# A change to a kernel

A Trainium2 kernel in Tile. Each change is traced through the code before it is run; then its result is given, and at the end why.

## The inputs

From the reference program:

~~~python
D_MODEL = 1024
BATCH = 1
SEQ = 256
DEPTH = 1
N_META = 16
DN_HEADS = 4
DN_HEAD_DIM = 128
DN_WIDTH = DN_HEADS * DN_HEAD_DIM
DN_CONV = 4
DN_CHUNK = 64
SB_HEADS = 8
SB_HEAD_DIM = 64
SB_WIDTH = SB_HEADS * SB_HEAD_DIM
SB_BLOCK = 128
N_BRANCH = 2
IN_COLS = 4 * DN_WIDTH + 2 * DN_HEADS + 3 * SB_WIDTH + N_BRANCH * D_MODEL
SPLIT_POINTS = [3 * DN_WIDTH, 4 * DN_WIDTH, 4 * DN_WIDTH + DN_HEADS, 4 * DN_WIDTH + 2 * DN_HEADS,
                4 * DN_WIDTH + 2 * DN_HEADS + 3 * SB_WIDTH]
COL_DN_V0 = 2 * DN_WIDTH
COL_SB_V0 = 4 * DN_WIDTH + 2 * DN_HEADS + 2 * SB_WIDTH
N_GROUPS = 4
EXPERTS_PER_GROUP = 8
TOP_K_IN_GROUP = 2
EXPERT_FF = 256
DEEPNORM_ALPHA = (2.0 * DEPTH) ** 0.25
DEEPNORM_BETA = (8.0 * DEPTH) ** -0.25
LN_EPS = 1e-5
RMS_EPS = 1e-6
kernel_name = "hybrid_gdn_stickbreak_hiermoe_block"
~~~

The reference program's inputs, by name, type and shape:

~~~text
x: float32 [1, 256, 1024]
meta_tokens: float32 [16, 1024]
ln_emb_g: float32 [1024]
ln_emb_b: float32 [1024]
w_in: float32 [1, 1024, 5640]
b_gate: float32 [1, 2, 1024]
dn_conv_w: float32 [1, 4, 1536]
dn_a_log: float32 [1, 4]
dn_dt_bias: float32 [1, 4]
dn_norm_g: float32 [1, 128]
w_branch_dn: float32 [1, 512, 1024]
w_branch_sb: float32 [1, 512, 1024]
w_out: float32 [1, 1024, 1024]
ln1_g: float32 [1, 1024]
ln1_b: float32 [1, 1024]
router_group_w: float32 [1, 1024, 4]
router_group_b: float32 [1, 4]
router_expert_w: float32 [1, 4, 1024, 8]
router_expert_b: float32 [1, 4, 8]
expert_w_gate: float32 [1, 4, 8, 1024, 256]
expert_w_up: float32 [1, 4, 8, 1024, 256]
expert_w_down: float32 [1, 4, 8, 256, 1024]
ln2_g: float32 [1, 1024]
ln2_b: float32 [1, 1024]
~~~

## The kernel

This version passes the check below. Parts that the changes do not touch are left out, as marked.

~~~python
from contextlib import ExitStack
import concourse.bass as bass
import concourse.tile as tile
from concourse import mybir
from concourse._compat import with_exitstack
F32 = mybir.dt.float32
F32R = mybir.dt.float32r
BF16 = mybir.dt.bfloat16
I32 = mybir.dt.int32
U32 = mybir.dt.uint32
AF = mybir.ActivationFunctionType
ALU = mybir.AluOpType
AX = mybir.AxisListType
PSUM = bass.MemoryType.PSUM
P = 128
D = 1024
KT = 8
NM = 16
NT = 256
L = NM + NT
HD = 4
HS = 8
NG = 4
EG = 8
NE = NG * EG
FF = 256
CAP = 64
NSLOT = 2 * NT
EXU = 11
EXL = 2
EXD = 2
NB = 4
ND = 2
POOLQ = (5, 7, 9, 11, 13, 15)
WB = 3
WR = 3
DVE_SUB = (6, 8, 10)
OVJ = 13
NW1 = 10
NW2 = 12
LN_EPS = 1e-5
RMS_EPS = 1e-6
ALPHA = 2.0 ** 0.25
NEG = -1.0e30
def f32(ap):
    return ap.bitcast(F32)
def bc(ap, shape):
    return ap.broadcast_to(shape)
def weave(fill, *chains):
    done = [0.0] * len(chains)
    live = [True] * len(chains)
    for _ in fill:
        for i, (g, n) in enumerate(chains):
            done[i] += n
            while live[i] and done[i] >= 1.0:
                done[i] -= 1.0
                live[i] = next(g, "end") != "end"
def drain(g):
    for _ in g:
        pass
@with_exitstack
def block_kernel(ctx: ExitStack, tc: tile.TileContext, io, out, dbg=None):
    nc = tc.nc
    V, A, G, T, S = nc.vector, nc.scalar, nc.gpsimd, nc.tensor, nc.sync
    ctx.enter_context(tc.manual_schedule(engines={mybir.EngineType.Pool}))
    A.preload_act_table_set("silu_and_others")
    const = ctx.enter_context(tc.tile_pool(name="const", bufs=1))
    psp_cm = tc.tile_pool(name="psp", bufs=1, space=PSUM)
    psp = psp_cm.__enter__()
    PB = {"acc": 2, "gd": 3, "sb": 3}
    def ps(tag, name):
        return psp.tile([P, 512], F32, tag=tag, bufs=PB[tag], name=name)
    def v4(t):
        return t.rearrange("p (h t) -> p h t", h=HD)
    late_cm = tc.tile_pool(name="late", bufs=1)
    lt = late_cm.__enter__()
    br_cm = tc.tile_pool(name="br", bufs=1)
    br = br_cm.__enter__()
    ht_cm = tc.tile_pool(name="ht", bufs=1)
    ht = ht_cm.__enter__()
    x0_cm = tc.tile_pool(name="x0", bufs=1)
    x0 = x0_cm.__enter__()
    xt = [x0.tile([P, D], F32, name=f"x{i}") for i in range(2)]
    xm = x0.tile([NM, D], F32, name="xm")
    rows = x0.tile([96, P], F32, name="rows")
# ... lines 86 to 93 left out
    NROW = 81
    wba = ht.tile([P, KT, 8], F32, name="wba")
    alog = ht.tile([P, HD], F32, name="alog")
    dtb = ht.tile([P, HD], F32, name="dtb")
    ident = const.tile([P, P], F32, name="ident")
    G.memset(ident, 0.0)
    G.affine_select(ident, ident, pattern=[[-1, P]], compare_op=ALU.not_equal, fill=1.0, base=0, channel_multiplier=1)
    one1 = const.tile([P, 1], F32, name="one1")
    V.memset(one1, 1.0)
    half = ht.tile([P, HD], F32, name="half")
    V.memset(half, 0.5)
    mhalf = const.tile([P, HD], F32, name="mhalf")
    V.memset(mhalf, -0.5)
    le = ht.tile([P, P], F32, name="le")
    G.memset(le, 1.0)
    G.affine_select(le, le, pattern=[[1, P]], compare_op=ALU.is_ge, fill=0.0, base=0, channel_multiplier=-1)
    gt = ht.tile([P, P], F32, name="gt")
    G.memset(gt, 1.0)
    G.affine_select(gt, gt, pattern=[[-1, P]], compare_op=ALU.is_gt, fill=0.0, base=0, channel_multiplier=1)
    ones = ht.tile([P, P], F32, name="ones")
    G.memset(ones, 1.0)
    def same(t, b, n):
        t = t.rearrange("p (r j) -> p r j", j=b)
        G.affine_select(t, t, pattern=[[-b, n // b], [0, b]], compare_op=ALU.is_ge, fill=0.0, base=0, channel_multiplier=1)
        G.affine_select(t, t, pattern=[[b, n // b], [0, b]], compare_op=ALU.is_ge, fill=0.0, base=b - 1, channel_multiplier=-1)
    lem = ht.tile([64, 64], F32, name="lem")
    G.tensor_copy(lem, le[:64, :64])
    same(lem, 16, 64)
    gtm = ht.tile([64, 64], F32, name="gtm")
    G.tensor_copy(gtm, gt[:64, :64])
    same(gtm, 16, 64)
    def norm_stats(xa, n, name):
        st = const.tile([P, 2, 6], F32, name=f"st_{name}", tag="st", bufs=3)
        for i in range(2):
            V.bn_stats(st[:n, i, :], xa[:n, i * 512:(i + 1) * 512])
        return row_stats(st, n, name)
    def row_stats(st, n, name):
        mv = const.tile([P, 2], F32, name=f"mv_{name}", tag="mv", bufs=8)
        V.bn_aggr(mv[:n], st[:n])
        r = const.tile([P, 1], F32, name=f"rs_{name}", tag="rs", bufs=8)
        G.tensor_scalar(r[:n], mv[:n, 1:2], LN_EPS, None, op0=ALU.add)
        G.tensor_tensor(r[:n], r[:n], mhalf[:n, :1], op=ALU.pow)
        return mv, r
    warm = x0.tile([P, 512], F32, name="warm")
# ... lines 138 to 148 left out
    cols = const.tile([P, NROW], F32, name="cols")
# ... lines 150 to 155 left out
    hTh = ht.tile([P, KT, L], F32R, name="hTh")
    hTl = ht.tile([P, KT, L], F32R, name="hTl")
    for k in range(KT):
# ... lines 159 to 161 left out
        hf = x0.tile([P, L], F32, name=f"hf{k}", tag="hf", bufs=3)
# ... lines 163 to 170 left out
    gs_cm = tc.tile_pool(name="gs", bufs=1, reuse_waits="tile")
    mx = gs_cm.__enter__()
    def load_split(src, name, pool=None, bufs=WB, sub=None):
        a, b = src.shape[1:]
        raw, wh, wl = (
            pl_.tile([P, 1024], dt, name=f"{n}_{name}", tag=n, bufs=bf).rearrange("p (a b) -> p a b", a=a)
            for n, dt, pl_, bf in (("wr", F32, lt, WR), ("wh", F32R, pool or lt, bufs), ("wl", F32R, pool or lt, bufs)))
        S.dma_start(raw, src)
        A.copy(wh, raw)
        (sub or V).tensor_sub(wl, raw, f32(wh))
        return wh, wl
    def mm3(pt, lh, ll, rh, rl, first, last):
        T.matmul(pt, lh, rh, start=first, stop=False)
        T.matmul(pt, lh, rl, start=False, stop=False)
        T.matmul(pt, ll, rh, start=False, stop=last)
    w_in = io["w_in"].rearrange("(k p) c -> p k c", p=P)
    todo, split = [], []
    def columns(c0, n, n0, use):
        todo.extend((c0 + j * P, n0, use, j) for j in range(n // P))
# ... lines 190 to 204 left out
    hsel = ht.tile([64, HD], F32, name="hsel")
    lt_ = ht.tile([P, P], F32, name="lt_")
    ltm = ht.tile([64, 64], F32, name="ltm")
    idb = const.tile([P, P], BF16, name="idb")
    ltb = const.tile([P, P], BF16, name="ltb")
    negu = ht.tile([P, P], BF16, name="negu")
    negm = ht.tile([P, P], BF16, name="negm")
    off = {b: ht.tile([P, P], F32, name=f"off{b}") for b in (4, 8, 16, 32, 64, 128)}
    n2 = ht.tile([P, P], F32, name="n2")
    def masks():
        G.memset(hsel, 1.0)
        G.affine_select(hsel, hsel, pattern=[[-16, HD]], compare_op=ALU.is_ge, fill=0.0, base=0, channel_multiplier=1)
        G.affine_select(hsel, hsel, pattern=[[16, HD]], compare_op=ALU.is_ge, fill=0.0, base=15, channel_multiplier=-1)
# ... lines 218 to 223 left out
        G.tensor_scalar(negu, gt, NEG, None, op0=ALU.mult)
# ... lines 225 to 235 left out
        G.affine_select(n2, n2, pattern=[[-1, P]], compare_op=ALU.not_equal, fill=1.0, base=0, channel_multiplier=1)
        yield
    qkv = mx.tile([P, 12, L], F32, name="qkv")
# ... lines 239 to 241 left out
    def conv_use(r):
        def use(pt, j):
            y = qkv[:, r + j, :]
            A.activation(y, pt[:, :L], AF.Identity, scale=ccol(3, r + j))
            for s in (1, 2, 3):
                V.scalar_tensor_tensor(y[:, s:], pt[:, :L - s], ccol(3 - s, r + j), y[:, s:], op0=ALU.mult, op1=ALU.add)
            A.activation(y, y, AF.Silu)
        return use
    zT = mx.tile([P, 4, NT], F32, name="zT")
    def z_use(pt, j):
        A.activation(zT[:, j, :], pt[:, NM:L], AF.Sigmoid)
        V.scalar_tensor_tensor(zT[:, j, :], pt[:, NM:L], ngcol, zT[:, j, :], op0=ALU.mult, op1=ALU.mult)
    odT = [br.tile([P, HD, NT], F32R, name=f"od{n}") for n in "hl"]
    sqT = mx.tile([P, 4, NT], F32, name="sqT")
    skT = mx.tile([P, 4, L], F32, name="skT")
    sv = [mx.tile([P, 512], F32, name=f"sv{i}") for i in range(2)]
    svm = [mx.tile([64, 512], F32, name=f"svm{i}") for i in range(2)]
    for t in svm:
        V.memset(t, 0.0)
    osT = [br.tile([P, 4, NT], F32R, name=f"os{n}") for n in "hl"]
    N0, N1 = NM + P, NM + 2 * P
    wms = [mx.tile([P, 64], F32, name=f"wm{i}") for i in range(2)]
    for w in wms:
        V.memset(w, 0.0)
    def sq_use(pt, j):
        A.copy(sqT[:, j, :], pt[:, NM:L])
    def sk_use(pt, j):
        A.copy(skT[:, j, :], pt[:, :L])
    def sv_use(pt, j):
        t = mx.tile([P, L], F32, name=f"svT{j}", tag="svT", bufs=2)
        A.copy(t, pt[:, :L])
        pt2 = ps("sb", f"psv{j}")
        for i, (n, c0) in enumerate(((P, NM), (P, NM + P), (NM, 0))):
            T.transpose(pt2[:n, i * P:(i + 1) * P], t[:, c0:c0 + n], ident)
        cs = slice(j * P, (j + 1) * P)
        for i in range(2):
            A.copy(sv[i][:, cs], pt2[:, i * P:(i + 1) * P])
            A.copy(svm[i][32 * i:32 * i + NM, cs], pt2[:NM, 2 * P:3 * P])
    gate = br.tile([P, 16, NT], F32, name="gate")
    def gate_use(pt, j):
        A.activation(gate[:, j, :], pt[:, NM:L], AF.Sigmoid, bias=bgcol(j))
# ... lines 283 to 295 left out
    wbh = mx.tile([P, KT, 8], F32R, name="wbh")
    wbl = mx.tile([P, KT, 8], F32R, name="wbl")
# ... lines 298 to 302 left out
    baT = mx.tile([8, 64 + NT], F32, name="baT")
# ... lines 304 to 309 left out
    bb = mx.tile([P, 9], F32, name="bb")
    aa = mx.tile([P, 9], F32, name="aa")
# ... lines 312 to 316 left out
    jm = mx.tile([64, 2, HD], F32, name="jm")
# ... lines 318 to 322 left out
    gg = mx.tile([P, 9], F32, name="gg")
    beta = mx.tile([P, 9], F32, name="beta")
    dec = mx.tile([P, 3, 8], F32, name="dec")
    decm = mx.tile([64, 1], F32, name="decm")
    nedec = mx.tile([P, 8], F32, name="nedec")
# ... lines 328 to 330 left out
    def gating():
        xin = mx.tile([P, 3, 9], F32, name="xin")
# ... lines 333 to 336 left out
        je = mx.tile([64, HD], F32, name="je")
# ... lines 338 to 343 left out
        zz = mx.tile([P, 9], F32, name="zz")
# ... lines 345 to 347 left out
        z2 = mx.tile([P, 9], F32, name="z2")
        V.tensor_mul(z2, zz, zz)
        poly = mx.tile([P, 9], F32, name="poly")
# ... lines 351 to 353 left out
        V.scalar_tensor_tensor(poly, poly, 1.0, zz, op0=ALU.add, op1=ALU.mult)
        V.tensor_scalar_mul(poly, poly, 2.0)
        V.scalar_tensor_tensor(poly, aa, 0.0, poly, op0=ALU.max, op1=ALU.add)
# ... lines 357 to 365 left out
    def invert(n, nh, mtf, name, box):
        bufs = 1 if n == 64 else 2
        def pst(nm):
            return ps("gd", f"{nm}{name}")[:n, :nh * n].rearrange("p (h t) -> p h t", h=nh)
        def level(b):
            mb = mx.tile([n, nh, n], F32R, name=f"mb{b}{name}", tag=f"mb{n}", bufs=2 * bufs)
            G.tensor_tensor(mb, mtf, bc(off[b][:n, None, :n], [n, nh, n]), op=ALU.mult)
            return mb
        pT = mx.tile([n, nh, n], F32R, name=f"pT{name}", tag=f"pT{n}", bufs=bufs)
        pN = mx.tile([n, nh, n], F32R, name=f"pN{name}", tag=f"pN{n}", bufs=bufs)
# ... lines 376 to 383 left out
        while b <= top:
# ... lines 385 to 388 left out
            xo = mx.tile([n, nh, n], F32R, name=f"xo{b}{name}", tag=f"xo{n}", bufs=bufs)
# ... lines 390 to 404 left out
        xo = mx.tile([n, nh, n], F32R, name=f"xo{name}", tag=f"xo{n}", bufs=bufs)
# ... lines 406 to 409 left out
        tT = mx.tile([n, nh, n], F32, name=f"tT{name}", tag=f"mb{n}", bufs=2 * bufs)
# ... lines 411 to 414 left out
    def junk():
        return mx.tile([P, P], F32, name="junk", tag="junk", bufs=2)
    def meta(box):
        kTm = mx.tile([P, 64], F32, name="kTm")
        vTm = mx.tile([P, 64], F32, name="vTm")
# ... lines 420 to 422 left out
        ssm = mx.tile([64, 1], F32, name="ssm")
        A.activation(junk()[:64], pk[:64, :P], AF.Square, accum_out=ssm)
        vsm = mx.tile([64, 1], F32, name="vsm")
        V.tensor_scalar_add(ssm, ssm, RMS_EPS)
        G.tensor_tensor(vsm, ssm, half[:64, :1], op=ALU.pow)
        sm = mx.tile([64, 1], F32, name="sm")
        V.reciprocal(sm, ssm)
        V.tensor_mul(sm, sm, beta[:64, 8:9])
        vscm = mx.tile([64, P], F32, name="vscm")
        coefm = mx.tile([64, 1], F32, name="coefm")
        V.tensor_mul(coefm, sm, decm)
        coef4 = mx.tile([64, HD], F32, name="coef4")
        V.tensor_scalar(coef4, hsel, coefm, None, op0=ALU.mult)
        kdm = mx.tile([64, HD, P], F32, name="kdm")
# ... lines 437 to 439 left out
        am = mx.tile([64, 64], F32, name="am")
# ... lines 441 to 444 left out
        em = mx.tile([64, 64], F32, name="em")
        A.activation(em, pd[:64, :64], AF.Exp)
        V.tensor_mul(em, em, ltm)
        mtfm = mx.tile([64, 1, 64], F32, name="mtfm")
# ... lines 449 to 460 left out
        vpm = mx.tile([64, P], F32, name="vpm")
# ... lines 462 to 465 left out
        St = mx.tile([P, HD, P], F32, name="St0", tag="St", bufs=2)
# ... lines 467 to 469 left out
    def local(c, box):
        tok = slice(NM + c * P, NM + (c + 1) * P)
        Aall = mx.tile([P, HD, P], F32, name=f"Aall{c}", tag="gtmp", bufs=2)
# ... lines 473 to 478 left out
        E = mx.tile([P, HD, P], F32, name=f"E{c}", tag="E", bufs=2)
        A.activation(E, pD, AF.Exp)
        Es = mx.tile([P, HD, P], F32, name=f"Es{c}", tag="gtmp", bufs=2)
# ... lines 482 to 486 left out
        ssk = mx.tile([P, HD], F32, name=f"ssk{c}")
# ... lines 488 to 490 left out
        if c == 0:
            kd = mx.tile([P, HD, P], F32, name=f"kd{c}")
            V.tensor_mul(kd, pk, bc(esuf(c)[:, :, None], [P, HD, P]))
        V.tensor_scalar_add(ssk, ssk, RMS_EPS)
        s = mx.tile([P, HD], F32, name=f"s{c}")
        V.reciprocal(s, ssk[:, :HD])
        V.tensor_mul(s, s, beta[:, 4 * c:4 * c + 4])
        vs = mx.tile([P, HD], F32, name=f"vs{c}")
# ... lines 499 to 503 left out
        mtf = mx.tile([P, HD, P], F32, name=f"mtf{c}", tag="mtf", bufs=2)
# ... lines 505 to 515 left out
        rq = mx.tile([P, HD], F32, name=f"rq{c}")
        for h in range(HD):
            A.activation(junk(), pq[:, h, :], AF.Square, accum_out=rq[:, h:h + 1])
        V.tensor_scalar(rq, rq, RMS_EPS, float(P), op0=ALU.add, op1=ALU.mult)
        G.tensor_tensor(rq, rq, mhalf, op=ALU.pow)
# ... lines 521 to 524 left out
        vsc = mx.tile([P, HD, P], F32, name=f"vsc{c}", tag="vsc", bufs=2)
# ... lines 526 to 532 left out
    def scan_state(c, st, box):
# ... lines 534 to 545 left out
        vt = mx.tile([P, HD, P], F32, name=f"vt{c}", tag="vt", bufs=1)
# ... lines 547 to 551 left out
        o = mx.tile([P, HD, P], F32, name=f"o{c}", tag="gtmp", bufs=2)
        for h in range(HD):
            A.activation(o[:, h, :], pqS[:, h, :], AF.Copy, scale=edec(c)[:, h:h + 1])
        if c == 0:
# ... lines 556 to 558 left out
            Sn = mx.tile([P, HD, P], F32, name=f"St{c + 1}", tag="St", bufs=2)
# ... lines 560 to 567 left out
        sso = mx.tile([P, HD], F32, name=f"sso{c}")
# ... lines 569 to 573 left out
        G.tensor_tensor(sso, sso, mhalf, op=ALU.pow)
# ... lines 575 to 581 left out
        of = mx.tile([P, HD, P], F32, name=f"of{c}", tag="gtmp", bufs=2)
# ... lines 583 to 588 left out
    def both(a, b):
        live = [a, b]
        while live:
            for g in list(live):
                if next(g, "end") == "end":
                    live.remove(g)
            yield
    def delta_net():
        st, boxes = [], ([], [])
        gating()
        yield
        m = meta(st)
        yield from both(both(local(0, boxes[0]), local(1, boxes[1])), m)
        for c in range(2):
            yield from scan_state(c, st, boxes[c])
    def stick_breaking():
        for j in range(4):
            po = ps("sb", f"po{j}")
            for e in range(2):
# ... lines 608 to 613 left out
                sg = mx.tile([P, N0 + N1], F32, name=f"sg{h}", tag="sg", bufs=3)
                kp = mx.tile([P, N0 + N1], F32, name=f"kp{h}", tag="kp", bufs=2)
# ... lines 616 to 629 left out
                wT = mx.tile([P, 3, P], F32, name=f"wT{h}", tag="wT", bufs=2)
                A.copy(wT.rearrange("p a b -> p (a b)"), pw[:, :3 * P])
                wTm = mx.tile([64, P], F32, name=f"wTm{h}", tag="wTm", bufs=2)
# ... lines 633 to 640 left out
            osf = mx.tile([P, NT], F32, name=f"osf{j}", tag="osf", bufs=2)
# ... lines 642 to 658 left out
    ex_cm = tc.tile_pool(name="ex", bufs=1, side="right", reuse_waits="tile")
    ex = ctx.enter_context(ex_cm)
    raw = {}
    units = []
    def unit(name):
        i = (len(units) - EXU - EXD) % (EXU + EXL) if len(units) >= EXU + EXD else EXL
        units.append(name)
        return (mp if i < EXL else ex).tile([P, 2048], F32, name=name, tag="ru", bufs=EXL if i < EXL else EXU)
    def load_pair(j):
        gu = {}
        for e in (2 * j, 2 * j + 1):
            for c in range(2):
                t = gu[e, c] = unit(f"gu{e}{c}").rearrange("p (a k f) -> p a k f", a=2, k=4)
                for i, nm in enumerate(("expert_w_gate", "expert_w_up")):
                    S.dma_start(t[:, i], io[nm][e].rearrange("(p k) f -> p k f", k=KT)[:, 4 * c:4 * c + 4, :])
        for e in (2 * j, 2 * j + 1):
            dn_ = unit(f"dn{e}").rearrange("p (r d) -> p r d", r=2)
            S.dma_start(dn_, io["expert_w_down"][e].rearrange("(p r) d -> p r d", r=2))
            raw[e] = ([gu[e, 0], gu[e, 1]], dn_)
    def load_rows(a, b):
        t = unit(a).rearrange("p (a d) -> p a d", a=2)
        for i, nm in enumerate((a, b)):
            S.dma_start(t[:, i, :], io[nm].partition_broadcast(P))
        return t[:, 0, :], t[:, 1, :]
    tl_cm = tc.tile_pool(name="tl", bufs=1, side="right", reuse_waits="tile")
    tl = tl_cm.__enter__()
    mgT = [tl.tile([P, KT, NT], F32R, name=f"mg{n}") for n in "hl"]
    wr = tl.tile([P, KT, NG + NE], F32, name="wr")
    wrs = const.tile([P, KT, NG + NE], F32, name="wrs")
    wrg = tl.tile([P, KT, NG], F32, name="wrg")
    wre = tl.tile([P, NG, KT, EG], F32, name="wre")
    bias = const.tile([P, NG + NE], F32, name="bias")
    g1, b1 = (const.tile([P, KT], F32, name=f"{n}1") for n in "gb")
# ... lines 692 to 707 left out
    wsum = const.tile([P, NG + NE], F32, name="wsum")
    V.tensor_copy(wsum, pws[:, :NG + NE])
    for f in range(0, KT, 2):
        ws = [(load_split(io[nm][:, f * P:(f + 2) * P].rearrange("(k p) c -> p k c", p=P), f"{nm}{f}"), o_)
              for nm, o_ in (("w_branch_dn", odT), ("w_branch_sb", osT))]
        for j in range(2):
# ... lines 714 to 720 left out
            t0 = tl.tile([P, NT], F32, name=f"m0{f + j}", tag="m0", bufs=2)
            t1 = tl.tile([P, NT], F32, name=f"m1{f + j}", tag="m1", bufs=2)
# ... lines 723 to 728 left out
    wo_cm = tc.tile_pool(name="wo", bufs=1, reuse_waits="tile")
    wo = wo_cm.__enter__()
    xr = [tl.tile([P, D], F32, name=f"xr{i}") for i in range(2)]
    gb = [tl.tile([P, D], F32, name=f"gb{i}", tag="gb", bufs=2) for i in range(2)]
# ... lines 733 to 738 left out
        G.tensor_tensor(xr[i], xr[i], gb[0], op=ALU.mult)
        G.tensor_tensor(xr[i], xr[i], gb[1], op=ALU.add)
    h1 = [const.tile([P, D], F32, name=f"h1_{i}") for i in range(2)]
    lg = const.tile([P, 2, NG + NE], F32, name="lg")
    hv = [h1[t].rearrange("p (q k) -> p k q", k=KT) for t in range(2)]
    norm = []
    def logits(t, h1T):
        for k4 in range(2):
            pt = ps("gd" if k4 else "sb", f"h1T{t}{k4}")
            for k in range(4):
                T.transpose(pt[:, k * P:(k + 1) * P], hv[t][:, 4 * k4 + k, :], ident)
            (V.tensor_copy, A.copy)[k4](h1T[:, 4 * k4:4 * k4 + 4, :], pt.rearrange("p (k t) -> p k t", k=4))
        plg = ps("gd", f"plg{t}")[:, :NG + NE]
        for k in range(KT):
            T.matmul(plg, h1T[:, k, :], wrs[:, k, :], start=k == 0, stop=k == KT - 1)
        mv, r = row_stats(st1[t], P, f"l1{t}")
        nmu, nmr = (const.tile([P, 1], F32, name=f"{n}{t}") for n in ("nmu", "nmr"))
        V.tensor_scalar_mul(nmu, mv[:, 0:1], -1.0)
        V.tensor_mul(nmr, nmu, r)
        V.scalar_tensor_tensor(lg[:, t], wsum, nmu, plg, op0=ALU.mult, op1=ALU.add)
        V.scalar_tensor_tensor(lg[:, t], lg[:, t], r, bias, op0=ALU.mult, op1=ALU.add)
        norm.append((r, nmr))
    st1 = [const.tile([P, 2, 6], F32, name=f"st1{i}") for i in range(2)]
    for n in range(2):
# ... lines 763 to 769 left out
        for t in range(2):
            ts_ = slice(t * P, (t + 1) * P)
            for k in range(KT):
                wh, wl = ws[k // 2]
                mm3(pts[t], mgT[0][:, k, ts_], mgT[1][:, k, ts_], wh[:, k % 2, :], wl[:, k % 2, :], k == 0, k == KT - 1)
            V.scalar_tensor_tensor(h1[t][:, ns], xr[t][:, ns], ALPHA, pts[t], op0=ALU.mult, op1=ALU.add)
            V.bn_stats(st1[t][:, n, :], h1[t][:, ns])
            if n and t == 0:
                logits(t, tl.tile([P, KT, P], F32, name=f"h1T{t}", tag="gb", bufs=2))
# ... lines 779 to 781 left out
    mo = ctx.enter_context(tc.tile_pool(name="mo", bufs=1, reuse_waits="tile"))
    rt_cm = tc.tile_pool(name="rt", bufs=1, reuse_waits="tile")
    rt = rt_cm.__enter__()
    xnh = rt.tile([P, 2, KT, P], F32R, name="xnh")
    xnl = rt.tile([P, 2, KT, P], F32R, name="xnl")
    desc = rt.tile([P, EG], F32, name="desc")
    G.iota(desc, [[-1, EG]], base=EG, channel_multiplier=0, allow_small_or_imprecise_dtypes=True)
    oneb = rt.tile([P, P], BF16, name="oneb")
    G.memset(oneb, 1.0)
    iot = rt.tile([P, NSLOT], F32, name="iot")
    G.iota(iot, [[1, NSLOT]], base=0, channel_multiplier=0, allow_small_or_imprecise_dtypes=True)
    ready = {}
    def split_q(e, q, sub):
        wh, wl = (mo.tile([P, 1024], F32R, name=f"{n}{e}{q}", tag=n, bufs=NB).rearrange("p (a k f) -> p a k f", k=2, a=2) for n in ("wh", "wl"))
        src = raw[e][0][q // 2][:, :, 2 * (q % 2):2 * (q % 2) + 2, :]
        A.copy(wh, src)
        sub.tensor_sub(wl, src, f32(wh))
        ready[e, q] = wh, wl
    quarters = iter([(e, q) for e in range(NE) for q in range(4)])
    def split_next(n, sub):
        for _ in range(n):
            e, q = next(quarters, (NE, 0))
            if e < NE:
                split_q(e, q, G if 4 * e + q in POOLQ else sub)
    ln1 = [mo.tile([P, D], F32, name=f"{n}1r", tag=t_, bufs=ND) for n, t_ in (("g", "dh"), ("b", "dl"))]
    for v, nm in zip(ln1, ("ln1_g", "ln1_b")):
        S.dma_start(v, io[nm].partition_broadcast(P))
    split_next(2, G)
    logits(1, mo.tile([P, KT, P], F32, name="h1T1", tag="xs", bufs=1))
    psp_cm.__exit__(None, None, None)
    psm = ctx.enter_context(tc.tile_pool(name="psm", bufs=1, space=PSUM, reuse_waits="tile"))
    def pm(tag, name):
        return psm.tile([P, 512], F32, tag=tag, bufs=2 if tag == "g" else 1, name=name)
    for t in range(2):
        r, nmr = norm[t]
        A.activation(h1[t], h1[t], AF.Identity, bias=nmr, scale=r)
        A.copy(xnh[:, t], hv[t])
        G.tensor_sub(xnl[:, t], hv[t], f32(xnh[:, t]))
    split_next(NB - 2, G)
    for t in range(2):
        for v, op in zip(ln1, (ALU.mult, ALU.add)):
            G.tensor_tensor(h1[t], h1[t], v, op=op)
    smod = mo.tile([P, 1], F32, name="smod")
    G.iota(smod[:CAP], [[0, 1]], base=0, channel_multiplier=1, allow_small_or_imprecise_dtypes=True)
    G.iota(smod[CAP:], [[0, 1]], base=0, channel_multiplier=1, allow_small_or_imprecise_dtypes=True)
    gl = lg[:, :, :NG]
    def warm_up(src, n, name):
        pwm = pm("g", name)
        for _ in range(n):
            T.matmul(pwm[:src.shape[1], :P], src, ident, start=True, stop=True)
    warm_up(lg.rearrange("p t c -> p (t c)"), NW1, "pwm1")
    def r2(name, n=1):
        return rt.tile([P, 2, n], F32, name=name)
    def argmax(x, n, name):
        m, a, b, o = r2(f"{name}m"), r2(f"{name}a", n), r2(f"{name}b"), r2(f"{name}o", n)
        V.tensor_reduce(m, x, axis=AX.X, op=ALU.max)
        V.tensor_tensor(a, x, bc(m, [P, 2, n]), op=ALU.is_equal)
        V.tensor_mul(a, a, bc(desc[:, None, :n], [P, 2, n]))
        V.tensor_reduce(b, a, axis=AX.X, op=ALU.max)
        V.tensor_tensor(o, a, bc(b, [P, 2, n]), op=ALU.is_equal)
        return m, o
    gm, og = argmax(gl, NG, "g")
    ogx = bc(og[:, :, :, None], [P, 2, NG, EG])
    sl4 = rt.tile([P, 2, NG, EG], F32, name="sl4")
    V.tensor_mul(sl4, lg[:, :, NG:].rearrange("p t (g e) -> p t g e", g=NG), ogx)
# ... lines 847 to 849 left out
    V.scalar_tensor_tensor(s8, o1, NEG, s8, op0=ALU.mult, op1=ALU.add)
    m2, o2 = argmax(s8, EG, "b")
    AA, CW = [], []
    for i, o_ in enumerate((o1, o2)):
        a = rt.tile([P, 2, NG, EG], F32, name=f"as{i}")
        V.tensor_mul(a, ogx, bc(o_[:, :, None, :], [P, 2, NG, EG]))
        AA.append(a.rearrange("p t g e -> p t (g e)"))
    asb = rt.tile([P, 2, NE], BF16, name="asb")
# ... lines 858 to 864 left out
    rkc = rt.tile([P, 3, NE], F32, name="rkc")
# ... lines 866 to 868 left out
    offs = rt.tile([P, NE], F32, name="offs")
    V.tensor_tensor_scan(offs, bc(one1, [P, NE]), cnt, 0.0, op0=ALU.mult, op1=ALU.add)
    V.tensor_sub(offs, offs, cnt)
    pos = rt.tile([P, 2, NE], F32, name="pos")
    V.tensor_add(pos, rk, bc(offs[:, None, :], [P, 2, NE]))
    psel = []
    for i in range(2):
        q, b = rt.tile([P, 2, NE], F32, name=f"q{i}"), r2(f"po{i}")
        V.tensor_mul(q, pos, AA[i])
        V.tensor_reduce(b, q, axis=AX.X, op=ALU.add)
        psel.append(b)
    xp = ctx.enter_context(tc.tile_pool(name="xp", bufs=1, side="right", reuse_waits="tile"))
    XS = xp.tile([P, KT, NSLOT + CAP], F32, name="XS")
    XA = xp.tile([P, KT, 2 * CAP], F32, name="XA")
    S2 = rt.tile([P, 2, NSLOT], F32R, name="S2")
    S1 = [S2[:, t, :] for t in range(2)]
    px = {}
    def gather(c, k, tag):
        pt = px[c, k] = pm(tag, f"px{c}{k}").rearrange("p (k s) -> p k s", k=2)
        for i in range(2):
            for t in range(2):
                s_ = S1[t][:, c * NT:(c + 1) * NT]
                T.matmul(pt[:, i, :], xnh[:, t, k + i, :], s_, start=t == 0, stop=False)
                T.matmul(pt[:, i, :], xnl[:, t, k + i, :], s_, start=False, stop=t == 1)
    def affine(dst, src, k, act):
        if act:
            A.activation(dst, src, AF.Identity, bias=b1[:, k:k + 1], scale=g1[:, k:k + 1])
        else:
            V.tensor_scalar(dst, src, g1[:, k:k + 1], b1[:, k:k + 1], op0=ALU.mult, op1=ALU.add)
    for c in range(2):
        cs_ = slice(c * NT, (c + 1) * NT)
        for t in range(2):
            s_ = S1[t][:, cs_]
            V.tensor_scalar(s_, iot[:, cs_], psel[0][:, t, :], None, op0=ALU.is_equal)
            V.scalar_tensor_tensor(s_, iot[:, cs_], psel[1][:, t, :], f32(s_), op0=ALU.is_equal, op1=ALU.add)
        for k in range(0, KT, 2):
            gather(c, k, ("g", "g", "t", "y")[k // 2] if c else f"y{k // 4}{k // 2 % 2}")
            if c == 0:
                for i in range(2):
                    affine(XA[:, k + i, :], px[c, k][:, i, :2 * CAP], k + i, i)
    offi = mo.tile([1, NE], I32, name="offi")
    V.tensor_copy(offi, offs[:1])
    def slots(e):
        h = e % 2
        hi, lo = slice(CAP * h, CAP * h + CAP), slice(CAP * (1 - h), CAP * (1 - h) + CAP)
        off_ = nc.values_load(offi[0:1, e:e + 1], engines=(mybir.EngineType.Activation, mybir.EngineType.DVE), min_val=0, max_val=CAP if e < 2 else NSLOT) if e else 0
        xs = mo.tile([P, KT, P], F32R, name=f"xs{e}", tag="xs" if e != 1 else "dl", bufs=1 if e != 1 else ND)
        win = (XA if e < 2 else XS)[:, :, bass.ds(off_, CAP)] if e else XA[:, :, :CAP]
        A.copy(xs[:, :, hi], win)
        V.tensor_sub(xs[:, :, lo], win, f32(xs[:, :, hi]))
        return xs, hi, lo
    xs0 = slots(0)
    for c in (1, 0):
        for k in range(KT):
            affine(XS[:, k, c * NT:(c + 1) * NT], px[c, k - k % 2][:, k % 2, :], k, k % 2)
    cmax = rt.tile([1, 1], F32, name="cmax")
    V.tensor_reduce(cmax, cnt[:1], axis=AX.X, op=ALU.max)
    cmi = mo.tile([1, 1], I32, name="cmi")
    V.tensor_copy(cmi, cmax)
    mrk = rt.tile([P, 2, NE], BF16, name="mrk")
    t0 = rt.tile([P, 2, NE], F32, name="mrk0")
    V.scalar_tensor_tensor(t0, rk, 1.0, asb, op0=ALU.add, op1=ALU.mult)
# ... lines 931 to 934 left out
    rkT = mo.tile([NE, NT], BF16, name="rkT")
    A.copy(rkT, prk[:NE, :NT])
    ge, gp, dm = r2("ge", NG), r2("gp"), r2("dm")
    V.tensor_sub(ge, gl, bc(gm, [P, 2, NG]))
    A.activation(ge, ge, AF.Sigmoid, scale=-1.0)
    V.reciprocal(ge, ge)
    V.tensor_scalar_add(ge, ge, -1.0)
    V.tensor_reduce(gp, ge, axis=AX.X, op=ALU.add)
    V.reciprocal(gp, gp)
    V.tensor_sub(dm, m1, m2)
    for i in range(2):
# ... lines 946 to 948 left out
        c = rt.tile([P, 2, NE], F32, name=f"cw{i}")
        V.tensor_mul(c, AA[i], bc(w_, [P, 2, NE]))
        CW.append(c)
    cov = mo.tile([P, 2, NE], F32, name="cov")
    V.tensor_add(cov, CW[0], CW[1])
    V.scalar_tensor_tensor(cov, rk, float(CAP), cov, op0=ALU.is_ge, op1=ALU.mult)
    pcs = pm("y", "pcs")
    for i in range(2):
        q, a = rt.tile([P, 2, NE], F32, name=f"qr{i}"), r2(f"rs{i}")
        V.tensor_mul(q, rk, AA[i])
        V.tensor_reduce(a, q, axis=AX.X, op=ALU.add)
        for t in range(2):
            rh = rt.tile([P, P], F32, name=f"rh{t}{i}", tag="rh", bufs=2)
            V.tensor_scalar(rh.rearrange("p (a s) -> p a s", a=2), bc(iot[:, None, :CAP], [P, 2, CAP]), a[:, t, :], None, op0=ALU.is_equal)
            T.matmul(pcs[:, :NE], rh, CW[i][:, t, :], start=t + i == 0, stop=t + i == 2)
    cs = mo.tile([P, NE // 2], F32, name="cs")
# ... lines 965 to 968 left out
    mp = ctx.enter_context(tc.tile_pool(name="mp", bufs=1, reuse_waits="tile"))
    xsd, pgd, gsd, scd, hid, pyd = {0: xs0}, {}, {}, {}, {}, {}
    def gate_up(e, q):
        xs = xsd[e][0]
        if q == 0:
            pgd[e] = pm("g", f"pg{e}")
        wh, wl = ready.pop((e, q))
        for k in range(2):
            T.matmul(pgd[e], xs[:, 2 * q + k, :], wh[:, :, k, :], start=q + k == 0, stop=False)
            T.matmul(pgd[e], xs[:, 2 * q + k, :], wl[:, :, k, :], start=False, stop=q == 3 and k == 1)
    def gathered(e):
        _, hi, lo = xsd.pop(e)
        pg = pgd.pop(e)
        gl_ = mp.tile([P, 512], F32, name=f"gl{e}", tag="gl", bufs=1)
        A.copy(gl_[hi], pg[lo])
        if e % 2 == 0:
            gsd[e // 2] = mp.tile([P, 512], F32, name=f"gs{e // 2}", tag="gs", bufs=1)
        V.tensor_add(gsd[e // 2][hi], pg[hi], gl_[hi])
    def scatter_rows(j):
        pt = hid[j] = pm("t", f"pt{j}")
        for h in range(2):
            T.matmul(pt[CAP * h:CAP * h + CAP, NT:], bc(idb[:NE, 2 * j + h:2 * j + h + 1], [NE, CAP]), rkT, start=True, stop=True)
        sc = scd[j] = mp.tile([P, NT], F32R, name=f"sc{j}", tag="sc", bufs=2)
        V.tensor_scalar(sc, pt[:, NT:], smod, None, op0=ALU.is_equal)
    def activate(j):
        gs_ = gsd[j]
        sl_ = mp.tile([P, FF], F32, name=f"sl{j}", tag="sl", bufs=1)
        A.activation(sl_, gs_[:, :FF], AF.Silu)
        V.scalar_tensor_tensor(sl_, gs_[:, FF:], cs[:, j:j + 1], sl_, op0=ALU.mult, op1=ALU.mult)
        gsd[j] = sl_
    def turn(j):
        hv = gsd.pop(j).rearrange("p (q r) -> p r q", r=2)
        for r in range(2):
            T.transpose(hid[j][:, r * P:(r + 1) * P], hv[:, r, :], ident)
    def pad(j):
        hh, hl, hf = pads
        src = hid[j][:, :NT].rearrange("p (r s) -> p r s", r=2)
        A.copy(hh[:, :, :CAP], src[:, :, :CAP])
        A.copy(hf[:, :, CAP:], src[:, :, CAP:])
        V.tensor_sub(hl[:, :, :CAP], src[:, :, :CAP], f32(hh[:, :, :CAP]))
    def split_down(j, n):
        wh, wl = (mo.tile([P, 1024], F32R, name=f"{m}{j}{n}", tag=m, bufs=ND).rearrange("p (r d) -> p r d", r=2) for m in ("dh", "dl"))
        src = raw[2 * j][1][:, :, n * 512:(n + 1) * 512]
        A.copy(wh, src)
        G.tensor_sub(wl, src, f32(wh))
        ready[j, n, "d"] = wh, wl
    def down(j, n, i):
        if i == 0:
            pyd[j, n] = pm("g" if n and j == NE // 2 - 1 else "y", f"py{j}{n}")
        py, (hh, hl, hf) = pyd[j, n], pads
        ns = slice(n * 512, (n + 1) * 512)
        if i:
            for r in range(2):
                T.matmul(py, hf[:, r, :], raw[2 * j + 1][1][:, r, ns], start=False, stop=r == 1)
        else:
            wh, wl = ready.pop((j, n, "d"))
            for r in range(2):
                mm3(py, hh[:, r, :], hl[:, r, :], wh[:, r, :], wl[:, r, :], r == 0, False)
    def cut(j, n):
        py = pyd.pop((j, n))
        yh, yl = (mp.tile([P, 512], F32R, name=f"y{q}{j}{n}", tag=f"y{q}", bufs=1) for q in "hl")
        A.copy(yh, py)
        V.tensor_sub(yl, py, f32(yh))
        pyd[j, n] = yh, yl
    def scatter(j, n):
        for p_, part in enumerate(pyd.pop((j, n))):
            for t in range(2):
                T.matmul(y[t][n], scd[j][:, t * P:(t + 1) * P], part, start=j == 0 and not p_, stop=p_ == 1 and j == NE // 2 - 1)
    def overflow(t):
        for k4 in range(2):
            pt = pm("g", f"opt{t}{k4}")
            for k in range(4):
                T.transpose(pt[:, k * P:(k + 1) * P], h1[t].rearrange("p (q k) -> p k q", k=KT)[:, 4 * k4 + k, :], ident)
            V.tensor_copy(XA[:, 4 * k4:4 * k4 + 4, :], pt.rearrange("p (k t) -> p k t", k=4))
        with tc.For_i(0, NE, 1) as e:
            one = bass.ds(e, 1)
            occ = mp.tile([P, 1], F32, name="occ")
            V.tensor_copy(occ, cov[:, t, one])
            og = pm("g", f"og{t}")
            for k in range(KT):
                ogu = f32(mp.tile([P, 512], F32R, name="ogu", tag="yh", bufs=1)).rearrange("p (i f) -> p i f", i=2)
                for i, nm in enumerate(("expert_w_gate", "expert_w_up")):
                    S.dma_start(ogu[:, i], io[nm][one].rearrange("o (p k) f -> p (o k) f", k=KT)[:, k, :])
                T.matmul(og, XA[:, k, :], ogu, start=k == 0, stop=k == KT - 1)
            oh = mp.tile([P, FF], F32, name=f"oh{t}", tag="sl", bufs=1)
            A.activation(oh, og[:, :FF], AF.Silu)
            V.scalar_tensor_tensor(oh, og[:, FF:], occ, oh, op0=ALU.mult, op1=ALU.mult)
            pt = pm("t", f"ot{t}")
            for r in range(2):
                T.transpose(pt[:, r * P:(r + 1) * P], oh.rearrange("p (q r) -> p r q", r=2)[:, r, :], ident)
            oT = mp.tile([P, 512], F32, name=f"oT{t}", tag="gs", bufs=1)[:, :NT].rearrange("p (a b) -> p a b", a=2)
            A.copy(oT.rearrange("p a b -> p (a b)"), pt[:, :NT])
            for n in range(4):
                cs_ = slice(n * 256, (n + 1) * 256)
                odn = f32(mp.tile([P, 512], F32R, name="odn", tag="yl", bufs=1)).rearrange("p (r d) -> p r d", r=2)
                S.dma_start(odn, io["expert_w_down"][one].rearrange("o (p r) d -> p (o r) d", r=2)[:, :, cs_])
                py = pm("y", f"oy{t}{n}")
                for r in range(2):
                    T.matmul(py[:, :256], oT[:, r, :], odn[:, r, :], start=r == 0, stop=r == 1)
                V.scalar_tensor_tensor(h1[t][:, cs_], py[:, :256], 1.0 / ALPHA, h1[t][:, cs_], op0=ALU.mult, op1=ALU.add)
    G.memset(XS[:, :, NSLOT:], 0.0)
    warmed = mp.tile([P, 1], F32, name="warmed")
    al = mp.tile([P, P], F32, name="al")
    G.tensor_scalar(al, ident, ALPHA, None, op0=ALU.mult)
    pads = []
    for n in "hlf":
        q = mp.tile([P, 2, P], F32 if n == "f" else F32R, name=f"hd{n}")
# ... lines 1076 to 1080 left out
    NJ = NE // 2
    A.activation(warmed, one1, AF.Silu)
    xsd[1] = slots(1)
    for j in range(NJ):
        e = 2 * j
        for e_ in (e, e + 2):
            if e_ < NE and e_ not in raw:
                load_pair(e_ // 2)
        if j > 1:
            cut(j - 2, 1)
            pad(j - 1)
        if j == OVJ:
            scatter(j - 2, 1)
            most = nc.values_load(cmi[0:1, 0:1], min_val=0, max_val=NT)
            with tc.If(most > CAP):
                for t in range(2):
                    overflow(t)
        gate_up(e, 0)
        gate_up(e, 1)
        if j == 1:
            turn(0)
            pad(0)
        split_next(2, V)
        gate_up(e, 2)
        if j > 1 and j != OVJ:
            scatter(j - 2, 1)
        gate_up(e, 3)
        split_next(1, V)
        if j:
            split_down(j - 1, 1)
        gathered(e)
        if j:
            xsd[e + 1] = slots(e + 1)
        split_next(1, V)
        if j:
            down(j - 1, 0, 0)
            down(j - 1, 0, 1)
            cut(j - 1, 0)
        if j == NJ - 1:
            scatter(j - 1, 0)
            down(j - 1, 1, 0)
            down(j - 1, 1, 1)
            cut(j - 1, 1)
            scatter(j - 1, 1)
        gate_up(e + 1, 0)
        gate_up(e + 1, 1)
        split_next(2, V)
        gate_up(e + 1, 2)
        gate_up(e + 1, 3)
        scatter_rows(j)
        split_next(1, V)
        if j == NJ - 1:
            split_down(j, 0)
        gathered(e + 1)
        if e + 2 < NE:
            xsd[e + 2] = slots(e + 2)
        activate(j)
        split_down(j, int(j == NJ - 1))
        split_next(1, V)
        if j and j < NJ - 1:
            down(j - 1, 1, 0)
            down(j - 1, 1, 1)
            scatter(j - 1, 0)
        if j:
            turn(j)
        if j == OVJ + 1:
            for t in range(2):
                for n in range(2):
                    T.matmul(y[t][n], al, h1[t][:, n * 512:(n + 1) * 512], start=False, stop=False)
    pad(NJ - 1)
    for i in range(2):
        for n in range(2):
            down(NJ - 1, n, i)
            if i:
                cut(NJ - 1, n)
    for n in range(2):
        scatter(NJ - 1, n)
    ms.__exit__(None, None, None)
    g2, b2 = load_rows("ln2_g", "ln2_b")
    st2 = [const.tile([P, 2, 6], F32, name=f"st2{t}", tag="st", bufs=3) for t in range(2)]
    for n in range(2):
        for t in range(2):
            V.bn_stats(st2[t][:, n, :], y[t][n])
    mv2, nm2, rs2, nr2 = (const.tile([P, 2, w], F32, name=f"{n}2") for n, w in (("mv", 2), ("nm", 1), ("rs", 1), ("nr", 1)))
# ... lines 1165 to 1169 left out
    norm = [(nm2[:, t, :], rs2[:, t, :], nr2[:, t, :]) for t in range(2)]
    half_ = lambda t, n: (t, n, h1[t][:, n * 512:(n + 1) * 512], slice(n * 512, (n + 1) * 512))
    parts_ = [half_(0, 0), half_(0, 1), half_(1, 0)]
    for t, n, o, ns in parts_:
# ... lines 1174 to 1184 left out
_SHAPES = {
# ... lines 1186 to 1191 left out
def kernel(**inputs):
# ... lines 1193 to 1196 left out
    arrays, io = {}, {}
    for name, shape in _SHAPES.items():
        a = np.ascontiguousarray(np.asarray(inputs[name]).reshape(shape))
        arrays[name] = a
        io[name] = nc.dram_tensor(name, shape, mybir.dt.from_np(a.dtype), kind="ExternalInput").ap()
    out = nc.dram_tensor("out", (NT, D), F32, kind="ExternalOutput").ap()
# ... lines 1203 to 1207 left out
~~~

## The check

Each version is built for the chip and then run in the instruction-level simulator with its race detector on. The run must end, and the outputs must be finite and agree with the reference within bounds. A version can fail by a data race, a semaphore race, a deadlock, NaN or inf, wrong values, a read of memory that it has not written, or a refusal by the build. The simulator fills memory that was never written with NaN and refuses most reads of bytes that still belong to an earlier tile. Tile gives a tile its slot at its first write; tiles of one tag take their slots in the order in which the code first writes them, while other ready work may be reordered; a deadlock over slots is found when the kernel is built.

## Change 1, to the kernel above

~~~diff
--- before.py
+++ after.py
@@ -31,7 +31,7 @@
 EXD = 2
 NB = 4
 ND = 2
-POOLQ = (5, 7, 9, 11, 13, 15)
+POOLQ = (7, 9, 11, 13, 15)
 WB = 3
 WR = 3
 DVE_SUB = (6, 8, 10)
@@ -792,7 +792,8 @@
     G.iota(iot, [[1, NSLOT]], base=0, channel_multiplier=0, allow_small_or_imprecise_dtypes=True)
     ready = {}
     def split_q(e, q, sub):
-        wh, wl = (mo.tile([P, 1024], F32R, name=f"{n}{e}{q}", tag=n, bufs=NB).rearrange("p (a k f) -> p a k f", k=2, a=2) for n in ("wh", "wl"))
+        tags = (("wh", NB), ("wl", NB)) if (e, q) not in ((1, 0), (1, 1)) else (("dh", ND), ("dl", ND))
+        wh, wl = (mo.tile([P, 1024], F32R, name=f"{n}{e}{q}", tag=n, bufs=b).rearrange("p (a k f) -> p a k f", k=2, a=2) for n, b in tags)
         src = raw[e][0][q // 2][:, :, 2 * (q % 2):2 * (q % 2) + 2, :]
         A.copy(wh, src)
         sub.tensor_sub(wl, src, f32(wh))
@@ -803,9 +804,6 @@
             e, q = next(quarters, (NE, 0))
             if e < NE:
                 split_q(e, q, G if 4 * e + q in POOLQ else sub)
-    ln1 = [mo.tile([P, D], F32, name=f"{n}1r", tag=t_, bufs=ND) for n, t_ in (("g", "dh"), ("b", "dl"))]
-    for v, nm in zip(ln1, ("ln1_g", "ln1_b")):
-        S.dma_start(v, io[nm].partition_broadcast(P))
     split_next(2, G)
     logits(1, mo.tile([P, KT, P], F32, name="h1T1", tag="xs", bufs=1))
     psp_cm.__exit__(None, None, None)
@@ -818,9 +816,7 @@
         A.copy(xnh[:, t], hv[t])
         G.tensor_sub(xnl[:, t], hv[t], f32(xnh[:, t]))
     split_next(NB - 2, G)
-    for t in range(2):
-        for v, op in zip(ln1, (ALU.mult, ALU.add)):
-            G.tensor_tensor(h1[t], h1[t], v, op=op)
+    split_next(2, G)
     smod = mo.tile([P, 1], F32, name="smod")
     G.iota(smod[:CAP], [[0, 1]], base=0, channel_multiplier=1, allow_small_or_imprecise_dtypes=True)
     G.iota(smod[CAP:], [[0, 1]], base=0, channel_multiplier=1, allow_small_or_imprecise_dtypes=True)
@@ -912,7 +908,10 @@
         h = e % 2
         hi, lo = slice(CAP * h, CAP * h + CAP), slice(CAP * (1 - h), CAP * (1 - h) + CAP)
         off_ = nc.values_load(offi[0:1, e:e + 1], engines=(mybir.EngineType.Activation, mybir.EngineType.DVE), min_val=0, max_val=CAP if e < 2 else NSLOT) if e else 0
-        xs = mo.tile([P, KT, P], F32R, name=f"xs{e}", tag="xs" if e != 1 else "dl", bufs=1 if e != 1 else ND)
+        if e == 1:
+            xs = mp.tile([P, KT, P], F32R, name="xs1", tag="yy", bufs=1)
+        else:
+            xs = mo.tile([P, KT, P], F32R, name=f"xs{e}", tag="xs", bufs=1)
         win = (XA if e < 2 else XS)[:, :, bass.ds(off_, CAP)] if e else XA[:, :, :CAP]
         A.copy(xs[:, :, hi], win)
         V.tensor_sub(xs[:, :, lo], win, f32(xs[:, :, hi]))
@@ -1026,7 +1025,8 @@
                 mm3(py, hh[:, r, :], hl[:, r, :], wh[:, r, :], wl[:, r, :], r == 0, False)
     def cut(j, n):
         py = pyd.pop((j, n))
-        yh, yl = (mp.tile([P, 512], F32R, name=f"y{q}{j}{n}", tag=f"y{q}", bufs=1) for q in "hl")
+        yy = mp.tile([P, KT, P], F32R, name=f"yy{j}{n}", tag="yy", bufs=1).rearrange("p (a b) c -> p a (b c)", a=2)
+        yh, yl = yy[:, 0, :], yy[:, 1, :]
         A.copy(yh, py)
         V.tensor_sub(yl, py, f32(yh))
         pyd[j, n] = yh, yl
@@ -1045,27 +1045,28 @@
             occ = mp.tile([P, 1], F32, name="occ")
             V.tensor_copy(occ, cov[:, t, one])
             og = pm("g", f"og{t}")
-            for k in range(KT):
-                ogu = f32(mp.tile([P, 512], F32R, name="ogu", tag="yh", bufs=1)).rearrange("p (i f) -> p i f", i=2)
+            for k2 in range(0, KT, 2):
+                ogu = f32(mp.tile([P, KT, P], F32R, name="ogu", tag="yy", bufs=1)).rearrange("p (k i f) c -> p i k (f c)", k=2, i=2)
                 for i, nm in enumerate(("expert_w_gate", "expert_w_up")):
-                    S.dma_start(ogu[:, i], io[nm][one].rearrange("o (p k) f -> p (o k) f", k=KT)[:, k, :])
-                T.matmul(og, XA[:, k, :], ogu, start=k == 0, stop=k == KT - 1)
+                    S.dma_start(ogu[:, i], io[nm][one].rearrange("o (p k) f -> p (o k) f", k=KT)[:, k2:k2 + 2, :])
+                for k in range(2):
+                    T.matmul(og, XA[:, k2 + k, :], ogu[:, :, k, :], start=k2 + k == 0, stop=k2 + k == KT - 1)
             oh = mp.tile([P, FF], F32, name=f"oh{t}", tag="sl", bufs=1)
             A.activation(oh, og[:, :FF], AF.Silu)
             V.scalar_tensor_tensor(oh, og[:, FF:], occ, oh, op0=ALU.mult, op1=ALU.mult)
             pt = pm("t", f"ot{t}")
             for r in range(2):
                 T.transpose(pt[:, r * P:(r + 1) * P], oh.rearrange("p (q r) -> p r q", r=2)[:, r, :], ident)
-            oT = mp.tile([P, 512], F32, name=f"oT{t}", tag="gs", bufs=1)[:, :NT].rearrange("p (a b) -> p a b", a=2)
+            oT = mp.tile([P, 512], F32, name=f"oT{t}", tag="gl", bufs=1)[:, :NT].rearrange("p (a b) -> p a b", a=2)
             A.copy(oT.rearrange("p a b -> p (a b)"), pt[:, :NT])
-            for n in range(4):
-                cs_ = slice(n * 256, (n + 1) * 256)
-                odn = f32(mp.tile([P, 512], F32R, name="odn", tag="yl", bufs=1)).rearrange("p (r d) -> p r d", r=2)
+            for n in range(2):
+                cs_ = slice(n * 512, (n + 1) * 512)
+                odn = f32(mp.tile([P, KT, P], F32R, name="odn", tag="yy", bufs=1)).rearrange("p (r d) c -> p r (d c)", r=2)
                 S.dma_start(odn, io["expert_w_down"][one].rearrange("o (p r) d -> p (o r) d", r=2)[:, :, cs_])
                 py = pm("y", f"oy{t}{n}")
                 for r in range(2):
-                    T.matmul(py[:, :256], oT[:, r, :], odn[:, r, :], start=r == 0, stop=r == 1)
-                V.scalar_tensor_tensor(h1[t][:, cs_], py[:, :256], 1.0 / ALPHA, h1[t][:, cs_], op0=ALU.mult, op1=ALU.add)
+                    T.matmul(py, oT[:, r, :], odn[:, r, :], start=r == 0, stop=r == 1)
+                V.scalar_tensor_tensor(h1[t][:, cs_], py, 1.0 / ALPHA, h1[t][:, cs_], op0=ALU.mult, op1=ALU.add)
     G.memset(XS[:, :, NSLOT:], 0.0)
     warmed = mp.tile([P, 1], F32, name="warmed")
     al = mp.tile([P, P], F32, name="al")
@@ -1089,12 +1090,6 @@
         if j > 1:
             cut(j - 2, 1)
             pad(j - 1)
-        if j == OVJ:
-            scatter(j - 2, 1)
-            most = nc.values_load(cmi[0:1, 0:1], min_val=0, max_val=NT)
-            with tc.If(most > CAP):
-                for t in range(2):
-                    overflow(t)
         gate_up(e, 0)
         gate_up(e, 1)
         if j == 1:
@@ -1102,59 +1097,67 @@
             pad(0)
         split_next(2, V)
         gate_up(e, 2)
-        if j > 1 and j != OVJ:
+        if j > 1:
             scatter(j - 2, 1)
         gate_up(e, 3)
-        split_next(1, V)
-        if j:
-            split_down(j - 1, 1)
-        gathered(e)
         if j:
             xsd[e + 1] = slots(e + 1)
-        split_next(1, V)
+            gathered(e)
+            split_down(j - 1, 1)
+            split_next(2, V)
+        else:
+            gathered(e)
+            split_next(2, V)
+        if j == OVJ:
+            most = nc.values_load(cmi[0:1, 0:1], min_val=0, max_val=NT)
+            with tc.If(most > CAP):
+                for t in range(2):
+                    overflow(t)
         if j:
             down(j - 1, 0, 0)
             down(j - 1, 0, 1)
             cut(j - 1, 0)
-        if j == NJ - 1:
-            scatter(j - 1, 0)
-            down(j - 1, 1, 0)
-            down(j - 1, 1, 1)
-            cut(j - 1, 1)
-            scatter(j - 1, 1)
         gate_up(e + 1, 0)
         gate_up(e + 1, 1)
-        split_next(2, V)
+        if j:
+            split_next(2, V)
         gate_up(e + 1, 2)
         gate_up(e + 1, 3)
         scatter_rows(j)
         split_next(1, V)
-        if j == NJ - 1:
-            split_down(j, 0)
         gathered(e + 1)
+        activate(j)
         if e + 2 < NE:
             xsd[e + 2] = slots(e + 2)
-        activate(j)
-        split_down(j, int(j == NJ - 1))
+        split_down(j, 0)
         split_next(1, V)
-        if j and j < NJ - 1:
+        if j:
             down(j - 1, 1, 0)
             down(j - 1, 1, 1)
             scatter(j - 1, 0)
-        if j:
             turn(j)
+        if j == 3:
+            ln1 = load_rows("ln1_g", "ln1_b")
+        if j in (5, 6):
+            for v, op in zip(ln1, (ALU.mult, ALU.add)):
+                G.tensor_tensor(h1[j - 5], h1[j - 5], v, op=op)
         if j == OVJ + 1:
             for t in range(2):
                 for n in range(2):
                     T.matmul(y[t][n], al, h1[t][:, n * 512:(n + 1) * 512], start=False, stop=False)
-    pad(NJ - 1)
-    for i in range(2):
-        for n in range(2):
-            down(NJ - 1, n, i)
-            if i:
-                cut(NJ - 1, n)
-    for n in range(2):
-        scatter(NJ - 1, n)
+    j = NJ - 1
+    pad(j)
+    cut(j - 1, 1)
+    split_down(j, 1)
+    down(j, 0, 0)
+    scatter(j - 1, 1)
+    down(j, 0, 1)
+    cut(j, 0)
+    down(j, 1, 0)
+    scatter(j, 0)
+    down(j, 1, 1)
+    cut(j, 1)
+    scatter(j, 1)
     ms.__exit__(None, None, None)
     g2, b2 = load_rows("ln2_g", "ln2_b")
     st2 = [const.tile([P, 2, 6], F32, name=f"st2{t}", tag="st", bufs=3) for t in range(2)]
~~~

### Trace

1. The hunks, in order.
- POOLQ drops 5.
- `split_q`: quarters (1,0), (1,1) move to tags "dh"/"dl" (ND=2) in `mo`.
- Early `ln1` tiles, DMAs and affine of `h1` removed; `split_next(2, G)` added.
- `slots`: `xs1` moves to new tag "yy" in `mp`, bufs=1.
- `cut`: `yh`, `yl` become halves of one "yy" tile.
- `overflow`: `ogu`, `odn` on "yy" with new views; `oT` from "gs" to "gl"; `py` 512 wide.
- Main loop: overflow moved after `gathered(e)`; `slots(e + 1)` before `gathered(e)`; split counts changed; `ln1` through `load_rows` at j=3, applied at j=5, 6.
- Tail reordered.

2. Does each quarter exist before `ready.pop((e, q))`? Before the loop 2+2+2=6: (0,0..3), (1,0), (1,1). Trip 0: gate_up(0,0..1); split (1,2),(1,3); gate_up(0,2..3); split (2,0),(2,1); gate_up(1,0..3); (2,2); (2,3). Total 12. Trip j≥1 splits 2+2+2+1+1=8 and ends at 12+8j. Trip 1 begins with (2,0..3) ready, splits (3,0),(3,1), then (3,2),(3,3), and after gate_up(3,0..1) splits (4,0),(4,1). `load_pair` for e+2 at the loop head fills `raw[e+2]`; trip 15 exhausts the iterator, guarded by `if e < NE`. Every pop finds its key.

3. "wh"/"wl", 4 slots. Trip 0: (1,2),(1,3) take the slots of (0,0),(0,1); (2,0),(2,1) those of (0,2),(0,3); (2,2),(2,3) those of (1,2),(1,3). Later, each split follows the gate_up that frees its slot. At most four are live.

4. "dh"/"dl", 2 slots. (1,0),(1,1) fill both and are freed by gate_up(1,0..1) in trip 0, before `split_down(0, 0)`. In trip j `split_down(j - 1, 1)` takes the second slot; `down(j - 1, 0, 0)` frees the first before `split_down(j, 0)`. Tail: (15,0) holds one slot; `split_down(15, 1)` takes that of (14,1), consumed in trip 15. Both shapes are 4096 bytes per partition.

5. "yy", 1 slot. Order of first writes: `xs1`, then `yy00` (trip 1), then per trip `yy(j-2,1)`, `yy(j-1,0)`. `xs1` is written by `A.copy(xs[:, :, hi], win)` and `V.tensor_sub(xs[:, :, lo], ...)`, all 128 columns, and is last read by gate_up(1,3). `cut(j - 2, 1)` follows `scatter(j - 2, 0)` of the trip before, and `scatter(j - 2, 1)` precedes `cut(j - 1, 0)`. The view "p (a b) c -> p a (b c)" gives two contiguous 512-element halves. Tail: cut(14,1), scatter(14,1), cut(15,0), scatter(15,0), cut(15,1), scatter(15,1) alternate, so one slot suffices.

6. PSUM "y", 1 bank; "g", 2 banks. `py(j-1,0)` is taken after `cut(j - 2, 1)` has read `py(j-2,1)`; `py(j-1,1)` after `cut(j - 1, 0)`. Tail: `cut(14, 1)` precedes `down(15, 0, 0)`; `py(15,1)` is on "g", where pg30 and pg31 are already gathered. `start` is on scatter(0,0) and (0,1), the first writes of each `y[t][n]`, and the `al` matmuls at j=14 precede the stop at j=15.

7. `slots(e + 1)` on the single "xs" slot waits for gate_up(e,3), written just above it; `gathered(e)` only pops slices and reads `pg`. `pad(j - 1)` reads `hid[j-1]` after `turn(j - 1)` and before `scatter_rows(j)` takes "t". In the tail `pad(15)` follows down(14,1,·), the last readers of `pads`. No cycle here.

8. What is live at the `tc.If` in trip 13? "yy" is free after scatter(11,1); "y" after cut(11,1); "t" after pad(12); "sl" after turn(12); "gl" after the add in `gathered(26)`; both "g" banks after that gather. "gs" holds `gsd[13]`, which is why `oT` now sits on "gl". `XA` is last read by slots(1). Inside the loop body "yy" passes ogu×4, then odn×2, each read before the next is written.

9. The overflow views. `ogu`: [P,8,128] as k=2, i=2, f=2; `ogu[:, i]` is [P,2,256] with k step 512, matching the source `[:, k2:k2 + 2, :]`; `ogu[:, :, k, :]` is gate then up, 512 columns, as `og[:, :FF]`, `og[:, FF:]` expect. `odn` is [P,2,512]; `py` is 512 fp32, one bank, the limit the Trainium skill gives on "PSUM — Partial Sum Buffer". DMAs write through the `f32` view, so no cast is asked of the sync queue.

10. Who reads `h1` between the normalisation and the moved affine? `xnh`, `xnl` were taken before the affine already. The next printed readers are overflow (j=13) and the `al` matmuls (j=14), after j=5, 6. Lines 965–968 and 1076–1080 are left out.

11. Does `load_rows` in mid-loop break the `unit` ring? Index u<13 goes to `ex` (11 slots); afterwards u≡0,1 mod 13 go to `mp` (2 slots). Pair p≤4 holds 6p..6p+5; ln1 is u=30; pair p≥5 holds 6p+1..6p+6. `mp` units: 13,14,26,27,39,40,52,53,65,66,78,79,91,92. `ex` first-write order, each waiting on the tile 11 before: 0..12, 15..25, 28..38, 41..51. So 30 waits on 17 (dn5, last read in trip 3, above the load). 43 (gu14,0, loaded at the head of trip 6) waits on 30, released by the GpSimd ops at the end of trip 6.

12. Is 43 needed before that release? Splits (14,0),(14,1) stand in trip 6 after gate_up(13,1), ahead of the ln1 ops in text. Pool is under `manual_schedule`, so its order may be fixed. Ahead of the ln1 ops for j=6 on Pool stands `G.tensor_sub` of `split_down(6, 0)`. It needs `A.copy(wh, src)`, dn12 (u=41, waiting on 28, gu9,1, freed in trip 4) and a "dh" slot freed in trip 6. Tags "dh" and "wh" differ, so that copy is not bound by tag order to follow the stalled copy of (14,0). Indices 56, 57 are outside POOLQ, so those subs run on V. Gathered(13) and activate(6) do not need expert 14. The chain ends in release of u=30, provided the stalled copy is not queued first.

13. Other shifted waits. 47 (dn14) waits on 34, 48 on 35 (dn10, freed trip 6), 45 on 32. `mp`: 39 on 26 (gu8,·); 52 on 39; 53 (dn16) on 40; 65 on 52; 66 on 53 (dn16, freed by split_down(8,1) in trip 9), where 66 is dn21 (pair 10 holds 61..66), first needed in trip 11; 78 on 65 (dn20, freed trip 11), 78 being dn25, needed trip 13; 79 (gu26,0, needed late trip 12) on 66 (dn21, freed by down(10,1,1) in trip 11). 91 (gu30,0, needed late trip 14) on 78 (dn25, freed trip 13). These all point backwards.

14. Space: "yy" (4096 bytes) replaces "yh"+"yl" (2048+2048); ln1 reuses a ring slot. No growth.

15. Weighing. Tile draws the semaphores, all tag counts close, and shapes and flags hold. The riskiest place is ln1 holding unit 30 until the end of trip 6 while gu14,0 waits for its slot: a slot deadlock at build is possible if the copy of (14,0) is queued before that of `split_down(6, 0)`. The op that releases unit 30, `G.tensor_tensor(h1[j - 5], h1[j - 5], v, op=op)`, has inputs that do not depend on expert 14. The forecast is a pass, with deadlock the main alternative.

Verdict before the run: it passes the check (chance of passing: 66 in 100).

### Result

The version passed the check.

## Why change 1 passed

A near version deadlocked:

~~~text
DeadlockException: Deadlock detected!
Tile wh30_3851 (needed by I-3853, InstTensorCopy from kernel.py::798) is waiting for a slot of tag 'wh' of pool 'mo' (bufs=4); all of that tag's slots are held by wh20_3813, wh21_3817, wh22_3830, wh23_3834.
Tile gu61_4051 (needed by I-4052, InstDMACopy from kernel.py::673) is waiting for a slot of tag 'ru' of pool 'ex' (bufs=11); all of that tag's slots are held by dn0_3299, dn1_3301, dn2_3315, dn3_3317, dn4_3895, dn5_3897, gu30_3309, gu31_3312, gu40_3883, gu51_3892, gu60_4048.
[cut]
~~~

From that version to this one:

~~~diff
--- before.py
+++ after.py
@@ -1120,5 +1120,6 @@
         gate_up(e + 1, 0)
         gate_up(e + 1, 1)
-        split_next(2, V)
+        if j:
+            split_next(2, V)
         gate_up(e + 1, 2)
         gate_up(e + 1, 3)
~~~

The tightest count is tags "wh"/"wl" in `mo`, `NB = 4`. The change puts quarters (1,0) and (1,1) on "dh"/"dl", so `gate_up(e + 1, 0)` and `gate_up(e + 1, 1)` in trip 0 free no "wh" slot. `if j:` before `split_next(2, V)` skips two splits there. Trip 0 then ends with 12 quarters split: 10 on "wh", 6 of them consumed, 4 live, (2,0) to (2,3).

Without the guard 14 are split, 12 on "wh", and 6 would be live. The `split_next(1, V)` after `scatter_rows(j)` reaches (3,0) while wh20 to wh23 hold all four slots, exactly the holders named for wh30_3851. Their first release is `gate_up(2, 0)` in trip 1. That needs `xs2` from `slots(e + 2)`, whose `A.copy` stands after the copy of (3,0) on ScalarE. The message is cut, so the edge that closes the cycle is not shown; this one is a candidate. The wait of gu61_4051 likely follows: gu30 and gu31 keep their "ru" slots until expert 3 is split.

The message shows the full tag; the rule is read from the code: a new tile of a full tag needs a holder whose last reader does not depend on work behind that write. The near version's deadlock is found at build and gives no program. The passing version on the chip: not run.

The trace in hindsight. Steps 2 and 3 decided it: 12 quarters, four live "wh" slots.

Step 11, "each waiting on the tile 11 before", was a guess and is false: gu60 (unit 18) holds a slot while dn1 (unit 5), 11 `ex` tiles earlier, still does. At the head of trip 6, units 30, 35, 36, 41, 42 and 43 to 48 make 11, so 43 need not wait on 30; the doubt of steps 12 and 15 falls away. Step 12, "28, gu9,1": 28 is dn8, last read by `split_down(4, 1)` in trip 5, not trip 4; gu9,1 is 27. Step 13, "26 (gu8,·)": 26 is gu9,0; its pairings rest on the same guess. Step 10 left omitted lines unchecked; the pass settles them for the tested inputs.

To carry over. When a change moves some prefetched tiles of a rotating tag to another tag, recount the live tiles of the first tag trip by trip, because consuming the moved tiles frees none of its slots. An allocation that follows, in the code, the reader that frees the slot it takes (one that no earlier tile of its tag has still to take) is safe; one that stands ahead of that reader is safe only if the reader does not depend on work held behind the waiting write.
